# A change to a kernel

A Trainium2 kernel in raw Bass for eight cores. Each change is traced through the code before it is run; then its result is given, and at the end why.

## The inputs

From the reference program:

~~~python
D_MODEL = 2048
BATCH = 2
SEQ = 4096
DEPTH = 1
DEC_BATCH = 4
DEC_SEQ = 2048
MIX_WIDTH = D_MODEL
ATTN_WIDTH = MIX_WIDTH // 2
FOURIER_WIDTH = MIX_WIDTH - ATTN_WIDTH
HEAD_DIM = 128
N_HEADS = ATTN_WIDTH // HEAD_DIM
N_FOURIER_GROUPS = 4
FOURIER_GROUP_DIM = FOURIER_WIDTH // N_FOURIER_GROUPS
ROPE_THETA = 500000.0
ROPE_DIM = HEAD_DIM // 4
DILATED_PATTERNS = ((128, 1), (512, 4), (2048, 16))
QUERY_BLOCK = 128
RMS_EPS = 1e-6
IN_WIDTH = 4 * ATTN_WIDTH + 2 * FOURIER_WIDTH
def setup_inputs(seed: int = 0) -> dict:
    key = jax.random.key(seed)
    ks = jax.random.split(key, 8)
    nrm = jax.random.normal
    f32 = jnp.float32
    return {
        'x_prompt': nrm(ks[0], (BATCH, SEQ, D_MODEL), f32),
        'x_sample': nrm(ks[1], (DEC_BATCH, DEC_SEQ, D_MODEL), f32),
        'rms_gain': 1.0 + 0.02 * nrm(ks[2], (DEPTH, D_MODEL), f32),
        'w_in': nrm(ks[3], (DEPTH, D_MODEL, IN_WIDTH), f32) * (D_MODEL ** -0.5),
        'q_norm_gain': 1.0 + 0.02 * nrm(ks[4], (DEPTH, HEAD_DIM), f32),
        'k_norm_gain': 1.0 + 0.02 * nrm(ks[5], (DEPTH, HEAD_DIM), f32),
        'w_fourier': nrm(ks[6], (DEPTH, N_FOURIER_GROUPS, FOURIER_GROUP_DIM, FOURIER_GROUP_DIM), f32) * (FOURIER_GROUP_DIM ** -0.5),
        'w_out': nrm(ks[7], (DEPTH, MIX_WIDTH, D_MODEL), f32) * (MIX_WIDTH ** -0.5),
    }
~~~

## The kernel

This version passes the check below. Parts that the changes do not touch are left out, as marked.

~~~python
import math
from contextlib import ExitStack
import numpy as np
import ml_dtypes
import concourse.bass as bass
import concourse.mybir as mybir
from concourse.bass_utils import run_bass_kernel_spmd
F32 = mybir.dt.float32
BF16 = mybir.dt.bfloat16
AF = mybir.ActivationFunctionType
ALU = mybir.AluOpType
NT = 2048
DM = 2048
EPS = 1e-6
ATT_SCALE = 128 ** -0.5
BF = ml_dtypes.bfloat16
NXQ = 6
NW = 5
# ... lines 19 to 37 stand in the diff
X_SQUARES = {X_FROM[b] + i: 8 * b + 2 * i for b in X_FROM for i in range(4)}
X_ROOT = {X_FROM[b] + 4: b for b in X_FROM}
X_LOADS = {0: [(1, 2), (1, 3), (2, 0), (2, 1)], 8: [(2, 2), (2, 3), (3, 0), (3, 1)],
# ... lines 41 to 43 left out
class Item:
    def __init__(self, unit, sub, where, b):
        self.unit = unit
        self.kind, self.idx, _ = UNITS[unit]
        self.where, self.b = where, b
        self.own = where == "own"
# ... lines 50 to 55 stand in the diff
        if u < 4 or wheres == ("oth",):
            if i == 0:
                items += [Item(u + j, sub, wheres[0], b) for b in range(4) for j in range(4) for sub in range(2)]
        else:
            items += [Item(u, sub, where, b) for sub in range(2) for where in wheres
                      for b in range(N_TOKEN_BLOCKS[where])]
    n_act = n_dve = n_qk = n_ot = 0
    ot_stores = [0] * NO
    seen = set()
    for n, it in enumerate(items):
        it.n = n
        it.first = it.unit not in seen
# ... lines 68 to 85 left out
ITEMS, OT_STORES, N_EV = make_items()
N_QK = sum(it.qk for it in ITEMS)
FIRST_QK = min(it.n for it in ITEMS if it.qk)
AFTER_QK = max(it.n for it in ITEMS if it.qk) + 5
FIRST_U_OWN = min(it.n for it in ITEMS if it.kind == "u" and it.own)
QK_FREED = [it.freed[1] for it in ITEMS if it.qk]
def group_after(it):
# ... lines 93 to 103 stand in the diff
N_BLOCKS = 24
N_GROUPS = 8
MASK_ROW = "LLLLRRRRLabababR"
MASK_SECOND = {"LabR": 128 * len(MASK_ROW), "abab": 128 * len(MASK_ROW) + 512}
MASK_COLS = 128 * len(MASK_ROW) + 1024
def score_blocks():
# ... lines 110 to 112 left out
    for g, d, residues, j0 in parts:
        nq = 16 // d
        for parity in range(2):
            pieces, kinds = [], ""
            for n, r in enumerate(residues):
                js = range(j0, j0 + 4) if d < 16 else [0]
                for i in range(nq + 1):
# ... lines 120 to 124 left out
                    c0 = 128 * (mine[0] - j0) + 128 * n
# ... lines 126 to 128 left out
            blocks.append(dict(group=g, d=d, r=residues[0], pieces=pieces, first=parity == 0 and d < 16,
                               last=parity == 1 and d != 4,
                               mask=MASK_SECOND[kinds] if d == 4 else 128 * MASK_ROW.index(kinds)))
    return blocks
def columns(t, p):
    c0, ncol = p["c0"], p["ncol"]
    if p["d"] == 4:
        return t[:].rearrange("p (j m) -> p j m", j=4)[:, :, c0 // 4:(c0 + ncol) // 4]
    return t[:, c0:c0 + ncol]
def queries(q, q16, p):
# ... lines 139 to 141 left out
    if p["d"] == 16:
        return q16[:, q0:q0 + ncol]
# ... lines 144 to 153 stand in the diff
SLICES = [(1, 2, 16, 16), (1025, 2, 16, 16), (0, 4, 0, 8), (2, 4, 8, 8)]
NG = 4
def build(debug=False):
    nc = bass.Bass("TRN2", target_bir_lowering=False)
    def D(name, shape, dt, kind="ExternalInput"):
        return nc.dram_tensor(name, shape, dt, kind=kind).ap()
    x_own = D("x_own", [NT, DM], F32)
    x_t = D("x_t", [N_XB, 4, 128, 2048], F32)
    rms_g = D("rms_g", [128, 16], F32)
    w_in = D("w_in", [24, 128, 4096], F32)
    qg = D("qg", [128, 1], F32)
    kg = D("kg", [128, 1], F32)
    w_f = D("w_f", [4, 256, 256], F32)
    w_out = D("w_out", [DM, DM], F32)
    ident_d = D("ident", [128, 128], BF16)
    ones_d = D("ones", [128, 128], BF16)
    onesf_d = D("onesf", [128, 128], F32)
    pswap_d = D("pswap", [128, 128], BF16)
    rope_d = D("rope", [2, 32, 1024 + NT], F32)
    masks_d = D("masks", [128, MASK_COLS], BF16)
    dft_d = D("dft", [128, 48, 512], BF16)
    csm_d = D("csm", [128, 4, 2, 256], BF16)
# ... lines 176 to 182 stand in the diff
    UOS = D("UOS", [8, 128, NT], BF16, kind="Internal")
    US = D("US", [32, 128, 1024], BF16, kind="Internal")
    with ExitStack() as st:
        sem = lambda name: st.enter_context(nc.semaphore(name))
        def SB(stack, name, shape, dt):
            return stack.enter_context(nc.sbuf_tensor("sb_" + name, shape, dt))
        def PS(stack, name, shape, dt):
            return stack.enter_context(nc.psum_tensor("ps_" + name, shape, dt))
        def SBn(stack, name, n, shape, dt):
            return [SB(stack, "%s%d" % (name, i), shape, dt) for i in range(n)]
        def PSn(stack, name, n, shape, dt):
            return [PS(stack, "%s%d" % (name, i), shape, dt) for i in range(n)]
        ident = SB(st, "ident", [128, 128], BF16)
        ones = SB(st, "ones", [128, 128], BF16)
        pswap = SB(st, "pswap", [128, 128], BF16)
        qg_t = SB(st, "qg_t", [128, 1], F32)
        kg_t = SB(st, "kg_t", [128, 1], F32)
# ... lines 200 to 206 stand in the diff
                with ExitStack() as s3:
                    xq = SBn(s3, "xq", NXQ, [128, 4, 512], F32)
                    sqb = SBn(s3, "sqb", 2, [128, 2, 512], F32)
                    xacc = SBn(s3, "xacc", 2, [128, 512], F32)
                    onesf = SB(s3, "onesf", [128, 128], F32)
                    g16 = SB(s3, "g16", [128, 16], F32)
                    rstd = SBn(s3, "rstd", 2, [128, 512], F32)
                with ExitStack() as s3:
                    cosT = SB(s3, "cosT", [32, 1024 + NT], F32)
                    sinT = SB(s3, "sinT", [32, 1024 + NT], F32)
# ... lines 217 to 220 left out
            with ExitStack() as s2:
                with ExitStack() as s3:
# ... lines 223 to 226 left out
                    p0 = SB(s3, "p0", [128, 1], F32)
                    fg = SBn(s3, "fg", 2, [128, 4096], BF16)
                    csm = SB(s3, "csm", [128, 4, 2, 256], BF16)
                    wfb = SB(s3, "wfb", [128, 4, 2, 256], BF16)
                    fx = SBn(s3, "fx", 2, [128, 2, 128], BF16)
                    ug = SBn(s3, "ug", NG, [128, 2, 256], BF16)
                    Gm = SB(s3, "Gm", [128, 4, 4, 2, 256], BF16)
            with ExitStack() as s2:
                pacc = PSn(s2, "pacc", NA, [128, 512], F32)
                pss = PSn(s2, "pss", 2, [128, 512], F32)
# ... lines 237 to 271 stand in the diff
                    yo = SBn(s2, "yo", NX, [128, 512], F32)
                    py = PSn(s2, "py", 4, [128, 512], F32)
        d_c = sem("d_c")
        d_xq = [sem("d_xq%d" % i) for i in range(NXQ)]
        d_w = [sem("d_w%d" % i) for i in range(NW)]
        d_rope = sem("d_rope")
        d_uo = [sem("d_uo%d" % i) for i in range(2)]
# ... lines 279 to 285 stand in the diff
        d_TB = [sem("d_TB%d" % i) for i in range(2)]
        d_ur = [sem("d_ur%d" % i) for i in range(4)]
        d_mf = sem("d_mf")
# ... lines 289 to 301 left out
        s_evA = sem("s_evA")
        s_evD = sem("s_evD")
# ... lines 304 to 306 left out
        s_rs = sem("s_rs")
        s_ppq = sem("s_ppq")
# ... lines 309 to 323 stand in the diff
        s_mixA = sem("s_mixA")
        s_gm = sem("s_gm")
# ... lines 326 to 331 left out
        s_fe = sem("s_fe")
        s_fq = sem("s_fq")
        s_p0 = sem("s_p0")
        s_g = sem("s_g")
        s_ug = sem("s_ug")
# ... lines 337 to 356 left out
        def sp_store_group(h, g):
            for k in range(16):
                n = 16 * g + k
                h.wait_ge(s_ug, n + 1)
                h.dma_start(out=US[2 * k:2 * k + 2, :, 256 * g:256 * g + 256].rearrange("t p c -> p t c"),
                            in_=ug[n % NG][:]).then_inc(d_ug[n % NG], 16)
        def sp_store_block(h, it):
            tsl = slice(512 * it.b, 512 * it.b + 512)
            if it.qk:
                h.wait_ge(s_rot, it.q + 1)
            else:
                h.wait_ge(s_evA, it.freed[1])
            src = ot[it.ot][:]
            if it.kind == "q":
                h.dma_start(out=QS[it.head, :, tsl], in_=src).then_inc(d_ot[it.ot], 16)
            elif it.kind == "ga":
                h.dma_start(out=GAS[it.head, :, tsl], in_=src).then_inc(d_ot[it.ot], 16)
            elif it.kind == "gf":
# ... lines 375 to 389 stand in the diff
                    sp_load_x(h, block, quarter)
                if n == FIRST_QK:
# ... lines 392 to 394 left out
                if n == AFTER_QK:
                    h.wait_ge(s_rot, N_QK)
                    h.dma_start(out=csm[:], in_=csm_d).then_inc(d_csm, 16)
                if n < len(ITEMS):
                    it = ITEMS[n]
                    if it.own and it.kind == "u" and it.b == 0:
                        if it.head == 0:
                            h.wait_ge(s_acc, FIRST_U_OWN)
                            sp_load_uo(h, 0)
                        if it.head + 1 < 8:
                            sp_load_uo(h, it.head + 1)
                    if not it.qk and not (it.own and it.kind == "u"):
                        sp_store_block(h, it)
# ... lines 408 to 424 stand in the diff
                h.wait_ge(s_po, 8 * (i - 1))
            at = {16: 16 * i, 8: 16 * i - 8 * (i - 2)}[n]
            h.dma_start(out=TB[i % 2][:, 0:n, :], in_=dft_d[:, at:at + n, :]).then_inc(d_TB[i % 2], 16)
        def sp_load_ur(h, q):
            at = (16 + 8 * q) % 32
            to = (urO if q < 2 else urE)[:, at % 16:at % 16 + 8, :]
            h.dma_start(out=to, in_=US[at:at + 8].rearrange("t p c -> p t c")).then_inc(d_ur[q], 16)
        def sp_program(h):
            for quarter in range(4):
                sp_load_x(h, 0, quarter)
            h.dma_start(out=ident[:], in_=ident_d).then_inc(d_c, 16)
# ... lines 436 to 442 left out
            h.wait_ge(d_w[0], 16)
            sp_load_x(h, 1, 0)
# ... lines 445 to 450 stand in the diff
            for o in range(NO):
# ... lines 452 to 475 stand in the diff
            sp_load_TB(h, 2)
            sp_load_TB(h, 3)
# ... lines 478 to 491 left out
                h.wait_ge(d_yo[i], 16 * 16)
        def pool_load_unit(h, u):
# ... lines 494 to 500 stand in the diff
            if k == 0:
                return
# ... lines 503 to 507 left out
        def pool_rotate(h, it):
            p = it.q % NS
            at = 512 * it.b + (1024 if it.own else 0)
            tsl = slice(at, at + 512)
            h.wait_ge(s_evD, it.freed[1])
            h.wait_ge(d_rope, 32)
            h.tensor_tensor(out=t1[p][:], in0=ot[it.ot][0:32, :], in1=cosT[:, tsl], op=ALU.mult).then_inc(s_t1, 1)
            h.wait_ge(s_t1, it.q + 1)
            h.wait_ge(s_t2, it.q + 1)
            h.tensor_tensor(out=ot[it.ot][0:32, :], in0=t1[p][:], in1=t2[p][:], op=ALU.add).then_inc(s_rot, 1)
        def pool_fold_odd(h, ct):
            f = fg[ct % 2]
            h.wait_ge(s_fs, ct + 1)
            if ct >= 2:
                h.wait_ge(s_g, 16 * (ct // 2))
            h.tensor_tensor(out=f[:, 2049:3072], in0=ud[:, 1:1024], in1=ud[:, 2047:1024:-1], op=ALU.add)
            h.tensor_tensor(out=f[:, 3072:4096], in0=ud[:, 0:1024], in1=ud[:, 2048:1024:-1],
                            op=ALU.subtract).then_inc(s_fq, 1)
        def pool_program(h):
# ... lines 527 to 533 left out
            loaded = 4
            for n in range(len(ITEMS) + 2):
                if n in X_SQUARES:
                    pool_x_sum(h, X_SQUARES[n])
                    pool_x_sum(h, X_SQUARES[n] + 1)
                if n == 12:
                    pool_load_unit(h, loaded)
                    loaded += 1
                if n < len(ITEMS) and n == last_item(ITEMS[n].unit) and loaded < len(UNITS):
                    pool_load_unit(h, loaded)
                    loaded += 1
                if n == AFTER_QK:
                    h.wait_ge(s_rot, N_QK)
                    h.dma_start(out=wfb[:], in_=w_f.rearrange("g (c p) e -> p g c e", p=128)).then_inc(d_wf, 16)
                if n == FIRST_U_OWN:
                    h.wait_ge(s_acc, FIRST_U_OWN)
                    h.memset(us[:, NT:NT + 1], 0.0)
                    h.memset(ud[:, NT:NT + 1], 0.0)
# ... lines 552 to 559 left out
            h.wait_ge(s_evD, N_EV["dve"])
            h.wait_ge(s_evA, N_EV["act"])
            for o in range(NO):
                h.wait_ge(d_ot[o], 16 * OT_STORES[o])
            for k in range(NG):
                h.wait_ge(d_ug[k], 16 * 64 // NG)
            h.wait_ge(s_fq, 8)
            for hd in range(8 + 1):
                if hd < 8:
                    h.wait_ge(d_hq[hd % 2], 16 * (hd // 2 + 1))
                    if hd >= 1:
                        h.wait_ge(s_sc, N_BLOCKS * hd)
                    h.tensor_copy(out=q16[:].rearrange("p (r m) -> p r m", r=16),
                                  in_=qT[hd % 2][:].rearrange("p (m r) -> p r m", r=16)).then_inc(s_q16, 1)
# ... lines 574 to 580 stand in the diff
            for g in range(4):
                if g == 2:
                    h.wait_ge(s_mixF, 32)
                wt = wo01 if g < 2 else wo23
                for hh in range(2):
                    c0 = 512 * g + 256 * hh
                    l0 = 512 * (g % 2) + 256 * hh
                    h.dma_start(out=wt[:, :, l0:l0 + 256],
                                in_=w_out[:, c0:c0 + 256].rearrange("(c p) n -> p c n", p=128)).then_inc(d_wo[g], 16)
# ... lines 590 to 594 left out
        def pe_wait_free(h, it):
            before = ITEMS[it.n - NA]
            if before.freed[0] == "act":
                h.wait_ge(s_evA, before.freed[1])
            else:
                h.wait_ge(s_evD, before.freed[1])
        def pe_item(h, it):
            a = it.n % NA
# ... lines 603 to 608 stand in the diff
            block = BLOCK0[it.where] + it.b
# ... lines 610 to 617 stand in the diff
            h.wait_ge(d_csm, 16)
            h.wait_ge(d_wf, 16)
            h.wait_ge(s_ln, N_QK)
            h.wait_ge(s_t2, N_QK)
            for k, (g, s, ck) in enumerate(GM_PIECES):
# ... lines 623 to 629 left out
        def pe_group(h, g):
            h.wait_ge(s_fe, 2 * g + 2)
            h.wait_ge(s_fq, 2 * g + 2)
            h.wait_ge(s_p0, 2 * (2 * g + 2))
            h.wait_ge(s_Gm, len(GM_PIECES))
            for k in range(16):
                n = 16 * g + k
                if n >= 4:
                    h.wait_ge(s_ug, n - 3)
# ... lines 639 to 646 left out
                m.then_inc(s_g, 1)
        def pe_proj(h):
            pe_x_sum(h, 0)
            for n in range(len(ITEMS) + 2):
# ... lines 651 to 668 left out
                if n >= 2 and ITEMS[n - 2].qk:
                    it = ITEMS[n - 2]
                    q = it.q
                    h.wait_ge(s_evD, it.freed[1])
# ... lines 673 to 689 stand in the diff
            block = BLOCKS[b]
            if b == 0:
                h.wait_ge(d_hk[sl], 16 * (hd // 2 + 1))
# ... lines 693 to 705 stand in the diff
        def pe_wait_group(h, hd, group):
# ... lines 707 to 748 stand in the diff
                for e in range(8):
                    n = 8 * i + e
                    if n >= 8:
                        h.wait_ge(s_mixF, n - 7)
                    for k in range(k_tiles):
# ... lines 754 to 757 left out
                        m = h.matmul(po[n % 8][:], lhsT=rows[:, (tile + k) % 16, 128 * e:128 * e + 128], rhs=TB[i % 2][:, k, :],
# ... lines 759 to 762 left out
            for n in range(64):
                g, t = n // 16, n % 16
                wt = wo01 if g < 2 else wo23
                l0 = 512 * (g % 2)
                if t == 0:
                    h.wait_ge(d_wo[g], 32)
# ... lines 769 to 775 stand in the diff
        def act_x_square(h, m):
            n = m // 2
# ... lines 778 to 786 left out
        def act_x_root(h, block):
# ... lines 788 to 793 left out
            h.activation(out=rstd[block % 2][:], in_=rstd[block % 2][:], func=AF.Exp, scale=-0.5).then_inc(s_xr, 1)
        def act_group(h, g):
            for k in range(16):
                n = 16 * g + k
                h.wait_ge(s_g, n + 1)
                if n >= NG:
                    h.wait_ge(d_ug[n % NG], 16 * (n // NG))
                h.copy(out=ug[n % NG][:], in_=pg[n % 4][:].rearrange("p (t c) -> p t c", t=2)).then_inc(s_ug, 1)
        def act_proj(h):
# ... lines 803 to 805 left out
            for n in range(len(ITEMS) + 1):
                if n < len(ITEMS):
# ... lines 808 to 814 left out
                    if n == FIRST_U_OWN:
                        for k, (g, s, ck) in enumerate(GM_PIECES):
                            h.wait_ge(s_gm, k + 1)
                            h.copy(out=Gm[:, g, s, ck, :], in_=pg[k % 4][:, 0:256]).then_inc(s_Gm, 1)
                    h.wait_ge(s_acc, n + 1)
                    if it.qk:
                        if it.q >= NS:
                            h.wait_ge(s_pss, it.q - NS + 1)
                        h.activation(out=sq[it.q % NS][:], in_=pacc[a][:], func=AF.Square).then_inc(s_sq, 1)
                    elif not (it.own and it.kind == "u"):
                        if it.ot_before:
                            h.wait_ge(d_ot[it.ot], 16 * it.ot_before)
                        if it.kind in "vu":
                            h.copy(out=ot[it.ot][:], in_=pacc[a][:]).then_inc(s_evA, 1)
                        else:
                            h.activation(out=ot[it.ot][:], in_=pacc[a][:], func=AF.Silu).then_inc(s_evA, 1)
# ... lines 831 to 835 left out
                if n >= 1 and ITEMS[n - 1].qk:
                    q = ITEMS[n - 1].q
                    h.wait_ge(s_pss, q + 1)
                    if q >= NS:
                        h.wait_ge(s_evD, QK_FREED[q - NS])
                    h.activation(out=rs[q % NS][:], in_=pss[q % 2][:], func=AF.Ln, scale=1.0 / 128,
                                 bias=EPS).then_inc(s_ln, 1)
                    h.wait_ge(s_ln, q + 1)
# ... lines 844 to 870 stand in the diff
                                 scale=-1.0).then_inc(s_reD, 1)
        def dve_x_pair(h, m):
# ... lines 873 to 891 left out
        def dve_fold(h, it):
            ct, blk = it.head, slice(512 * it.b, 512 * it.b + 512)
            h.wait_ge(s_acc, it.n + 1)
            if it.b == 0:
                h.wait_ge(d_uo[ct % 2], 16 * (ct // 2 + 1))
                if ct >= 1:
                    h.wait_ge(s_fq, ct)
                    h.wait_ge(s_p0, 2 * ct)
                    h.wait_ge(s_fe, ct)
# ... lines 901 to 903 left out
            m.then_inc(s_evD, 1)
# ... lines 905 to 908 left out
            h.wait_ge(s_evD, it.freed[1])
# ... lines 910 to 916 left out
            if ct >= 2:
                h.wait_ge(s_g, 16 * (ct // 2))
            h.wait_ge(d_c, 128)
            h.tensor_scalar(out=p0[:], in0=ud[:, 1024:1025], scalar1=minus_e, scalar2=None,
                            op0=ALU.mult).then_inc(s_p0, 1)
# ... lines 922 to 931 left out
            h.tensor_scalar(out=x[:, 1, 0:1], in0=fp[:, 512:513], scalar1=other_half, scalar2=None,
                            op0=ALU.mult).then_inc(s_fe, 1)
            h.wait_ge(s_p0, 2 * ct + 1)
            h.scalar_tensor_tensor(out=f[:, 2048:2049], in0=ud[:, 0:1], scalar=other_half, in1=p0[:],
                                   op0=ALU.mult, op1=ALU.add).then_inc(s_p0, 1)
        def dve_proj(h):
# ... lines 938 to 941 left out
            for n in range(len(ITEMS) + 2):
# ... lines 943 to 949 left out
                if n >= 1 and n - 1 < len(ITEMS) and ITEMS[n - 1].qk:
                    it = ITEMS[n - 1]
                    h.wait_ge(s_rs, it.q + 1)
                    if it.ot_before:
                        h.wait_ge(d_ot[it.ot], 16 * it.ot_before)
                    h.scalar_tensor_tensor(out=ot[it.ot][:], in0=pacc[it.n % NA][:],
                                           scalar=(qg_t if it.kind == "q" else kg_t)[:], in1=rs[it.q % NS][:],
                                           op0=ALU.mult, op1=ALU.mult).then_inc(s_evD, 1)
                if n >= 2 and ITEMS[n - 2].qk:
                    it = ITEMS[n - 2]
                    at = 512 * it.b + (1024 if it.own else 0)
                    tsl = slice(at, at + 512)
                    h.wait_ge(s_ppq, it.q + 1)
                    h.wait_ge(d_rope, 32)
                    if it.q >= NS:
# ... lines 965 to 977 stand in the diff
            bank = group % 2
            h.wait_ge(s_pv, N_BLOCKS * hd + b + 1)
            done = N_GROUPS * hd + group
# ... lines 981 to 992 stand in the diff
                            op=ALU.add).then_inc(s_aN, 1)
            h.tensor_tensor(out=vD, in0=pden[bank][:].rearrange("p (j m) -> p j m", j=4), in1=vD,
# ... lines 995 to 1010 stand in the diff
                    h.tensor_tensor(out=accN[hd % 2][:, cols], in0=accN[hd % 2][:, cols], in1=accD[hd % 2][:, cols],
                                    op=ALU.mult).then_inc(s_nD, 1)
            h.wait_ge(d_mf, 16)
            for i, (col, step, tile, k_tiles) in enumerate(SLICES):
# ... lines 1015 to 1021 stand in the diff
                h.wait_ge(d_xr[n % NX], 16 * (n // NX + 1))
                if n >= NX:
                    h.wait_ge(d_yo[n % NX], 16 * (n // NX))
                h.tensor_tensor(out=yo[n % NX][:], in0=py[n % 4][:], in1=xr[n % NX][:], op=ALU.add).then_inc(s_yo, 1)
# ... lines 1026 to 1035 left out
def _rope_tables(pos):
    half = 16
# ... lines 1038 to 1044 left out
def _dft_tables(kind):
    N = 2048 if kind == "S" else 4096
    first = 2048 if kind == "B" else 0
    def angle(n, k):
        return 2.0 * np.pi * ((n[:, None] * k[None, :]) % N).astype(np.float64) / N
    half, full = np.arange(512, dtype=np.int64), np.arange(1024, dtype=np.int64)
    out = []
    for col, step, tile, k_tiles in SLICES:
# ... lines 1053 to 1065 left out
def _csm_table(kind):
    S = 2048 if kind == "S" else 4096
    scale = 1.0 / math.sqrt(S * 256.0)
# ... lines 1069 to 1075 left out
def _sgn_table(kind):
    e = 1.0 if kind == "S" else -1.0
    own = 0.0 if kind == "S" else 1.0
# ... lines 1079 to 1093 left out
        block = np.concatenate([one[c] for c in kinds], axis=1)
# ... lines 1095 to 1100 left out
    if kind not in _CONST_CACHE:
# ... lines 1102 to 1104 left out
def make_in_maps(x_prompt, x_sample, rms_gain, w_in, q_norm_gain, k_norm_gain, w_fourier, w_out):
    ident = np.eye(128, dtype=np.float32).astype(BF)
# ... lines 1107 to 1112 left out
    shared = dict(
        rms_g=np.ascontiguousarray(rms_gain[0].reshape(16, 128).T),
        w_in=np.ascontiguousarray(w_in[0].reshape(16, 128, 24, 256).transpose(2, 1, 0, 3)).reshape(24, 128, 4096),
# ... lines 1116 to 1119 left out
        ident=ident, ones=ones, onesf=np.ones((128, 128), dtype=np.float32), pswap=psw,
# ... lines 1121 to 1123 left out
    for c in range(8):
        if c < 4:
            b, half = c // 2, c % 2
# ... lines 1127 to 1159 left out
~~~

## The check

Each version is built for the chip and then run in the instruction-level simulator with its race detector on. The run must end, and the outputs must be finite and agree with the reference within bounds. A version can fail by a data race, a semaphore race, a deadlock, NaN or inf, wrong values, a read of memory that it has not written, or a refusal by the build. The simulator fills memory that was never written with NaN and refuses most reads of bytes that still belong to an earlier tile. The race detector takes semaphore waits and drains, with what follows from them, as order. Queue order serves between TensorE's matmuls and transposes, except in the row-tile case below; on another engine it does not order a compute instruction's write after an earlier compute instruction's read, whatever the distance. It also counts as data races, when nothing orders them, two engines on one PSUM bank and 32-partition quadrant, reads included; two matmuls from different row tiles of one tiling mode into one bank and quadrant; and two Pool instructions in which different Q7 cores both read or both write the same 16 partitions, the cores being counted from each operand's start partition. A wait on an engine's compute instruction covers its earlier compute instructions. Most reads of SBUF or PSUM bytes last written under another tensor's name are refused, padding included.

## Change 1, to the kernel above

~~~diff
--- before.py
+++ after.py
@@ -19,19 +19,20 @@
 NA = 4
 NS = 3
 NO = 5
-NP = 4
+NP = 6
+NPS = 4
 NX = 4
 N_XB = 10
 BLOCK0 = {"own": 0, "oth": 4, "halo": 8}
 UNITS = ([("v", i, ("own",)) for i in range(4)]
          + [("ga", i, ("own",)) for i in range(4)]
          + [("u", i, ("oth",)) for i in range(4)]
-         + [("gf", i, ("own",)) for i in range(2)]
+         + [("gf", i, ("own",)) for i in range(3)]
          + [("q", i, ("own",)) for i in range(4)]
          + [("k", i, ("halo", "own")) for i in range(4)]
          + [("v", i, ("halo",)) for i in range(4)]
          + [("u", i, ("own",)) for i in range(4)]
-         + [("gf", i, ("own",)) for i in range(2, 4)])
+         + [("gf", i, ("own",)) for i in range(3, 4)])
 W_COL = {"q": 0, "k": 4, "v": 8, "ga": 12, "u": 16, "gf": 20}
 N_TOKEN_BLOCKS = {"own": 4, "oth": 4, "halo": 2}
 X_FROM = {1: 0, 2: 8, 3: 16, 4: 34, 5: 46, 6: 66, 7: 74, 8: 96, 9: 104}
@@ -50,6 +51,10 @@
         self.sub = sub
         self.head = 2 * self.idx + sub
         self.qk = self.kind in ("q", "k")
+        if self.kind == "v":
+            self.half = self.idx // 2
+            self.pair = unit - self.idx % 2
+            self.tile = 2 * (self.idx % 2) + sub
 def make_items():
     items = []
     for u, (kind, i, wheres) in enumerate(UNITS):
@@ -93,11 +98,19 @@
     if it.own and it.sub == 0 and it.b == 3:
         if it.kind == "u" and it.idx >= 1:
             return it.idx - 1
-        if it.kind == "gf" and it.idx == 2:
+        if it.kind == "gf" and it.idx == 3:
             return 3
     return None
+LAST_GROUP = max(it.n for it in ITEMS if group_after(it) is not None)
+def stored_before(n):
+    out = [0] * NO
+    for it in ITEMS[:n]:
+        if not (it.kind == "u" and it.own):
+            out[it.ot] = it.ot_before + (2 if it.kind in "kv" and not it.own else 1)
+    return out
 def last_item(unit):
-    return max(it.n for it in ITEMS if it.unit == unit)
+    pair = unit - UNITS[unit][1] % 2
+    return max(it.n for it in ITEMS if it.unit == unit or it.kind == "v" and it.pair == pair)
 def last_of_block(block):
     return max(it.n for it in ITEMS if it.where == "oth" and BLOCK0["oth"] + it.b == block)
 VBASE = {1: 0, 4: 17, 16: 37}
@@ -144,10 +157,6 @@
     r, m0 = q0 // 512, q0 % 512 // 4
     return q16[:].rearrange("p (j r m) -> p r j m", j=4, r=4)[:, r, :, m0:m0 + ncol // 4]
 BLOCKS = score_blocks()
-N_VT = 9
-VT_ORDER = sorted({(p["v"], p["first_key"], p["d"]) for b in BLOCKS for p in b["pieces"]})
-VT_GROUPS = [VT_ORDER[8 * g:8 * g + 8] for g in range(N_VT)]
-VT_AFTER = {2 * g + 5: g for g in range(N_VT)}
 ROW_SET = [0] * 4 + [1] * 4 + [0] * 4 + [1] * 4 + [2] * 8 + [3] * 8
 PADDED = {4: 0, 12: 1}
 GM_PIECES = [(g, s, ck) for g in range(4) for s in range(4) for ck in range(2)]
@@ -176,7 +185,7 @@
     sgn_d = D("sgn", [128, 4], F32)
     y = D("y", [NT, DM], F32, kind="ExternalOutput")
     KS = D("KS", [8, 128, 4096], BF16, kind="Internal")
-    VS = D("VS", [8, 128, 4096], BF16, kind="Internal")
+    VR = D("VR", [2, 4096, 512], BF16, kind="Internal")
     QS = D("QS", [8, 128, NT], BF16, kind="Internal")
     GAS = D("GAS", [8, 128, NT], BF16, kind="Internal")
     GFS = D("GFS", [8, 128, NT], BF16, kind="Internal")
@@ -200,7 +209,7 @@
         sgn = SB(st, "sgn", [128, 4], F32)
         with ExitStack() as sA:
             hTa = SB(sA, "hTa", [128, 16, NT], BF16)
-            wbf = SBn(sA, "wbf", NW, [128, 16, 256], BF16)
+            wbf = SB(sA, "wbf", [128, NW, 16, 256], BF16)
             ot = SBn(sA, "ot", NO, [128, 512], BF16)
             with ExitStack() as s2:
                 hTb = SB(s2, "hTb", [128, 16, 1024], BF16)
@@ -237,35 +246,36 @@
                 ppq = PSn(s2, "ppq", 2, [128, 512], F32)
                 pg = [pss[0], pss[1], ppq[0], ppq[1]]
         with ExitStack() as sM:
-            mixT = SB(sM, "mixT", [128, 16, NT], BF16)
+            mixA = SB(sM, "mixA", [128, 8, NT], BF16)
             TB0 = SB(sM, "TB0", [128, 16, 512], BF16)
             with ExitStack() as s2:
-                qT, kT, vT, Vd = [], [], [], []
-                for i in range(2):
-                    qT.append(SB(s2, "qT%d" % i, [128, NT], BF16))
-                    kT.append(SB(s2, "kT%d" % i, [128, 4096], BF16))
-                    vT.append(SB(s2, "vT%d" % i, [128, 4096], BF16))
-                    Vd.append(SB(s2, "Vd%d" % i, [128, 69, 128], BF16))
+                VA = SBn(s2, "VA", 2, [128, 32, 256], BF16)
+                accN = SBn(s2, "accN", 2, [128, NT], F32)
+                accD1 = SB(s2, "accD1", [128, NT], F32)
                 gaT = SB(s2, "gaT", [128, NT], BF16)
                 q16 = SB(s2, "q16", [128, NT], BF16)
                 PT = SBn(s2, "PT", NP, [128, 512], BF16)
-                accN = SBn(s2, "accN", 2, [128, NT], F32)
-                accD = SBn(s2, "accD", 2, [128, NT], F32)
                 mk = SB(s2, "mk", [128, MASK_COLS], BF16)
-                psc = PSn(s2, "psc", 2, [128, 512], F32)
+                VB0 = SB(s2, "VB0", [128, 37, 256], BF16)
+                kT0 = SB(s2, "kT0", [128, 4096], BF16)
+                qT0 = SB(s2, "qT0", [128, NT], BF16)
+                accD0 = SB(s2, "accD0", [128, NT], F32)
+                VB = [VB0, SB(s2, "VB1", [128, 37, 256], BF16)]
+                kT = [kT0, SB(s2, "kT1", [128, 4096], BF16)]
+                qT = [qT0, SB(s2, "qT1", [128, NT], BF16)]
+                accD = [accD0, accD1]
+                psc = PSn(s2, "psc", NPS, [128, 512], F32)
                 pnum = PSn(s2, "pnum", 2, [128, 512], F32)
                 pden = PSn(s2, "pden", 2, [128, 512], F32)
-                pvt = PSn(s2, "pvt", 2, [128, 8, 128], BF16)
             with ExitStack() as sCD:
+                mixF = SB(sCD, "mixF", [128, 8, NT], BF16)
                 with ExitStack() as s2:
+                    urE = SB(s2, "urE", [128, 16, 1024], BF16)
+                    SB(s2, "over_PT", [128, NP * 512 + MASK_COLS], BF16)
                     urO = SB(s2, "urO", [128, 16, 1024], BF16)
-                    urE = SB(s2, "urE", [128, 16, 1024], BF16)
-                    po = PSn(s2, "po", 8, [128, 512], F32)
-                with ExitStack() as s2:
-                    SB(s2, "over_urO", [128, 16, 1024], BF16)
-                    SB(s2, "over_urE", [128, 16, 1024], BF16)
                     TB = [TB0, SB(s2, "TB1", [128, 16, 512], BF16)]
                     wo01 = SB(s2, "wo01", [128, 16, 1024], BF16)
+                    po = PSn(s2, "po", 8, [128, 512], F32)
                 with ExitStack() as s2:
                     wo23 = SB(s2, "wo23", [128, 16, 1024], BF16)
                     xr = SBn(s2, "xr", NX, [128, 512], F32)
@@ -279,7 +289,9 @@
         d_ot = [sem("d_ot%d" % i) for i in range(NO)]
         d_ug = [sem("d_ug%d" % i) for i in range(NG)]
         d_mk = sem("d_mk")
-        d_hv = [sem("d_hv%d" % i) for i in range(2)]
+        d_v1 = [sem("d_v1%d" % i) for i in range(2)]
+        d_v4 = [sem("d_v4%d" % i) for i in range(2)]
+        d_v16 = [sem("d_v16%d" % i) for i in range(2)]
         d_hk = [sem("d_hk%d" % i) for i in range(2)]
         d_hq = [sem("d_hq%d" % i) for i in range(2)]
         d_ga = sem("d_ga")
@@ -309,15 +321,12 @@
         s_t1 = sem("s_t1")
         s_t2 = sem("s_t2")
         s_rot = sem("s_rot")
-        s_vt = sem("s_vt")
-        s_vd = sem("s_vd")
         s_q16 = sem("s_q16")
         s_sc = sem("s_sc")
         s_pt = sem("s_pt")
         s_pv = sem("s_pv")
         s_aN = sem("s_aN")
         s_aD = sem("s_aD")
-        s_aD0 = sem("s_aD0")
         s_lnD = sem("s_lnD")
         s_reD = sem("s_reD")
         s_nD = sem("s_nD")
@@ -375,15 +384,19 @@
                 h.dma_start(out=GFS[it.head, :, tsl], in_=src).then_inc(d_ot[it.ot], 16)
             elif it.kind == "u":
                 h.dma_start(out=UOS[it.head, :, tsl], in_=src).then_inc(d_ot[it.ot], 16)
+            elif it.kind == "v":
+                at = 512 * it.b + 128 * it.tile + (1024 if it.own else 0)
+                h.dma_start(out=VR[it.half, at:at + 128, :], in_=src).then_inc(d_ot[it.ot], 16)
+                if not it.own:
+                    h.dma_start(out=VR[it.half, at + 3072:at + 3200, :], in_=src).then_inc(d_ot[it.ot], 16)
             else:
-                T = KS if it.kind == "k" else VS
                 if it.own:
                     at = 1024 + 512 * it.b
-                    h.dma_start(out=T[it.head, :, at:at + 512], in_=src).then_inc(d_ot[it.ot], 16)
+                    h.dma_start(out=KS[it.head, :, at:at + 512], in_=src).then_inc(d_ot[it.ot], 16)
                 else:
-                    h.dma_start(out=T[it.head, :, tsl], in_=src).then_inc(d_ot[it.ot], 16)
+                    h.dma_start(out=KS[it.head, :, tsl], in_=src).then_inc(d_ot[it.ot], 16)
                     at = 3072 + 512 * it.b
-                    h.dma_start(out=T[it.head, :, at:at + 512], in_=src).then_inc(d_ot[it.ot], 16)
+                    h.dma_start(out=KS[it.head, :, at:at + 512], in_=src).then_inc(d_ot[it.ot], 16)
         def sp_proj(h):
             for n in range(len(ITEMS) + 2):
                 for block, quarter in X_LOADS.get(n, []):
@@ -408,17 +421,48 @@
                     g = group_after(it)
                     if g is not None:
                         sp_store_group(h, g)
+                    if n == LAST_GROUP:
+                        sp_load_first_head(h)
                 if n >= 2 and ITEMS[n - 2].qk:
                     sp_store_block(h, ITEMS[n - 2])
+        def sp_load_first_head(h):
+            h.wait_ge(s_fq, 8)
+            h.wait_ge(s_fe, 8)
+            h.wait_ge(s_p0, 16)
+            h.wait_ge(s_g, 64)
+            for o, stores in enumerate(stored_before(FIRST_U_OWN)):
+                h.wait_ge(d_ot[o], 16 * stores)
+            sp_load_head(h, 0)
+            h.dma_start(out=mk[:], in_=masks_d).then_inc(d_mk, 16)
+            sp_load_v1(h, 0)
+            sp_load_v4(h, 0)
         def sp_load_head(h, hd):
             sl = hd % 2
             if hd >= 2:
-                h.wait_ge(s_vt, N_VT * (hd - 1))
                 h.wait_ge(s_sc, N_BLOCKS * (hd - 1))
                 h.wait_ge(s_q16, hd - 1)
-            h.dma_start(out=vT[sl][:], in_=VS[hd]).then_inc(d_hv[sl], 16)
             h.dma_start(out=kT[sl][:], in_=KS[hd]).then_inc(d_hk[sl], 16)
             h.dma_start(out=qT[sl][:], in_=QS[hd]).then_inc(d_hq[sl], 16)
+        def v_rows(pair, first, n):
+            c0 = 256 * (pair % 2)
+            return VR[pair // 2, first:first + n, c0:c0 + 256]
+        def sp_load_v1(h, pair):
+            if pair >= 2:
+                h.wait_ge(s_pv, 2 * N_BLOCKS * (pair - 1))
+            h.dma_start(out=VB[pair % 2][:, 0:17, :], in_=v_rows(pair, 960, 2176).rearrange("(i p) c -> p i c", p=128)
+                        ).then_inc(d_v1[pair % 2], 16)
+        def sp_load_v4(h, pair):
+            for i in range(5):
+                h.dma_start(out=VB[pair % 2][:, 17 + i:37:5, :],
+                            in_=v_rows(pair, 768 + 512 * i, 512).rearrange("(p r) c -> p r c", r=4)
+                            ).then_inc(d_v4[pair % 2], 16)
+        def sp_load_v16(h, pair):
+            if pair >= 2:
+                h.wait_ge(s_pv, 2 * N_BLOCKS * (pair - 1))
+            for i in range(2):
+                h.dma_start(out=VA[pair % 2][:, i:32:2, :],
+                            in_=v_rows(pair, 2048 * i, 2048).rearrange("(p r) c -> p r c", r=16)
+                            ).then_inc(d_v16[pair % 2], 16)
         def sp_load_TB(h, i):
             first, step, tile, n = SLICES[i]
             if i >= 2:
@@ -445,6 +489,7 @@
             sp_load_x(h, 1, 1)
             sp_proj(h)
             h.wait_ge(s_acc, len(ITEMS))
+            sp_load_v16(h, 0)
             h.wait_ge(s_rot, N_QK)
             h.wait_ge(s_evD, N_EV["dve"])
             h.wait_ge(s_evA, N_EV["act"])
@@ -452,24 +497,30 @@
                 h.wait_ge(d_ot[o], 16 * OT_STORES[o])
             for k in range(NG):
                 h.wait_ge(d_ug[k], 16 * 64 // NG)
-            h.wait_ge(s_fq, 8)
-            h.dma_start(out=mk[:], in_=masks_d).then_inc(d_mk, 16)
-            sp_load_head(h, 0)
             h.dma_start(out=gaT[:], in_=GAS[0]).then_inc(d_ga, 16)
             for hd in range(8):
                 if hd + 1 < 8:
                     sp_load_head(h, hd + 1)
+                if hd % 2 == 0 and hd < 6:
+                    pair = hd // 2 + 1
+                    sp_load_v1(h, pair)
+                    sp_load_v4(h, pair)
+                    sp_load_v16(h, pair)
+                if hd == 6:
+                    sp_load_TB(h, 0)
+                    h.wait_ge(s_pv, 6 * N_BLOCKS)
+                    sp_load_ur(h, 0)
                 if hd == 7:
-                    sp_load_TB(h, 0)
-                    h.wait_ge(s_pv, 7 * N_BLOCKS)
-                    sp_load_ur(h, 0)
+                    h.wait_ge(s_sc, 7 * N_BLOCKS)
+                    h.wait_ge(s_q16, 7)
+                    h.wait_ge(s_nD, 4 * 7)
                     sp_load_ur(h, 1)
-                    h.dma_start(out=mixT[:, 8:16, :], in_=GFS.rearrange("c p k -> p c k")).then_inc(d_mf, 16)
                 if hd >= 1:
                     h.wait_ge(s_mixA, hd)
                     h.dma_start(out=gaT[:], in_=GAS[hd]).then_inc(d_ga, 16)
+            h.wait_ge(s_pv, 8 * N_BLOCKS)
+            h.dma_start(out=mixF[:], in_=GFS.rearrange("c p k -> p c k")).then_inc(d_mf, 16)
             h.wait_ge(s_mixA, 8)
-            h.wait_ge(s_pv, 8 * N_BLOCKS)
             sp_load_TB(h, 1)
             sp_load_ur(h, 2)
             sp_load_ur(h, 3)
@@ -494,7 +545,7 @@
             if u >= NW:
                 h.wait_ge(s_acc, last_item(u - NW) + 1)
             kind, i, _ = UNITS[u]
-            h.dma_start(out=wbf[u % NW][:], in_=w_in[W_COL[kind] + i].rearrange("p (c n) -> p c n", c=16)
+            h.dma_start(out=wbf[:, u % NW], in_=w_in[W_COL[kind] + i].rearrange("p (c n) -> p c n", c=16)
                         ).then_inc(d_w[u % NW], 16)
         def pool_x_sum(h, m):
             block, k = m // 8, m % 8
@@ -574,7 +625,7 @@
                 if hd >= 1:
                     h.wait_ge(s_nD, 4 * hd)
                     h.wait_ge(d_ga, 16 * hd)
-                    h.tensor_tensor(out=mixT[:, hd - 1, :], in0=accN[(hd - 1) % 2][:], in1=gaT[:],
+                    h.tensor_tensor(out=mixA[:, hd - 1, :], in0=accN[(hd - 1) % 2][:], in1=gaT[:],
                                     op=ALU.mult).then_inc(s_mixA, 1)
             h.wait_ge(s_mixA, 8)
             h.wait_ge(s_pv, 8 * N_BLOCKS)
@@ -603,6 +654,8 @@
             sl = it.unit % NW
             if it.first:
                 h.wait_ge(d_w[sl], 16 * (it.unit // NW + 1))
+                if it.kind == "v" and it.unit == it.pair:
+                    h.wait_ge(d_w[(it.unit + 1) % NW], 16 * ((it.unit + 1) // NW + 1))
             if it.n >= NA:
                 pe_wait_free(h, it)
             src = tokens(it)
@@ -610,8 +663,14 @@
             for c in range(16):
                 if c % 4 == 0:
                     h.wait_ge(s_h, 4 * block + c // 4 + 1)
-                m = h.matmul(pacc[a][:], lhsT=wbf[sl][:, c, 128 * it.sub:128 * it.sub + 128], rhs=src[:, c, :],
-                             start=c == 0, stop=c == 15)
+                if it.kind == "v":
+                    s0 = it.pair % NW
+                    m = h.matmul(pacc[a][:].rearrange("p (u e) -> p u e", u=2),
+                                 lhsT=src[:, c, 128 * it.tile:128 * it.tile + 128], rhs=wbf[:, s0:s0 + 2, c, :],
+                                 start=c == 0, stop=c == 15)
+                else:
+                    m = h.matmul(pacc[a][:], lhsT=wbf[:, sl, c, 128 * it.sub:128 * it.sub + 128], rhs=src[:, c, :],
+                                 start=c == 0, stop=c == 15)
                 if c == 15:
                     m.then_inc(s_acc, 1)
         def pe_maps(h):
@@ -673,17 +732,6 @@
                     if q >= 2:
                         h.wait_ge(s_t2, q - 1)
                     h.matmul(ppq[q % 2][:], lhsT=pswap[:], rhs=ot[it.ot][:], start=True, stop=True).then_inc(s_ppq, 1)
-        def pe_vtrans(h, hd, g):
-            sl = hd % 2
-            n = N_VT * hd + g
-            if g == 0:
-                h.wait_ge(d_hv[sl], 16 * (hd // 2 + 1))
-            if n >= 2:
-                h.wait_ge(s_vd, n - 1)
-            for j, (vi, k0, d) in enumerate(VT_GROUPS[g]):
-                m = h.transpose(out=pvt[n % 2][:, j, :], in_=vT[sl][:, k0:k0 + 127 * d + 1:d], identity=ident[:])
-                if j == len(VT_GROUPS[g]) - 1:
-                    m.then_inc(s_vt, 1)
         def pe_scores(h, hd, b):
             sl = hd % 2
             n = N_BLOCKS * hd + b
@@ -693,13 +741,13 @@
                 h.wait_ge(d_hq[sl], 16 * (hd // 2 + 1))
             if b == 8:
                 h.wait_ge(s_q16, hd + 1)
-            if n >= 2:
-                h.wait_ge(s_pt, n - 1)
-            h.matmul(psc[n % 2][:], lhsT=ident[:], rhs=mk[:, block["mask"]:block["mask"] + 512], start=True, stop=False)
+            if n >= NPS:
+                h.wait_ge(s_pt, n - NPS + 1)
+            h.matmul(psc[n % NPS][:], lhsT=ident[:], rhs=mk[:, block["mask"]:block["mask"] + 512], start=True, stop=False)
             for k, p in enumerate(block["pieces"]):
                 d, k0 = p["d"], p["first_key"]
                 last = k == len(block["pieces"]) - 1
-                m = h.matmul(columns(psc[n % 2], p), lhsT=kT[sl][:, k0:k0 + 127 * d + 1:d],
+                m = h.matmul(columns(psc[n % NPS], p), lhsT=kT[sl][:, k0:k0 + 127 * d + 1:d],
                              rhs=queries(qT[sl], q16, p), start=False, stop=last)
                 if last:
                     m.then_inc(s_sc, 1)
@@ -707,42 +755,48 @@
             n = N_GROUPS * hd + group - 2
             if n < 0:
                 return
-            b_hd, b_g = n // N_GROUPS, n % N_GROUPS
             h.wait_ge(s_aN, n + 1)
-            if b_g < 4:
-                h.wait_ge(s_aD0, 4 * b_hd + b_g + 1)
-            else:
-                h.wait_ge(s_aD, 4 * b_hd + b_g - 4 + 1)
+            h.wait_ge(s_aD, n + 1)
+        def v_tile(hd, v):
+            cols = slice(128 * (hd % 2), 128 * (hd % 2) + 128)
+            if v < VBASE[16]:
+                return VB[hd // 2 % 2][:, v, cols]
+            return VA[hd // 2 % 2][:, v - VBASE[16], cols]
         def pe_values(h, hd, b):
             n = N_BLOCKS * hd + b
             block = BLOCKS[b]
             bank = block["group"] % 2
             num, den = pnum[bank], pden[bank]
             h.wait_ge(s_pt, n + 1)
-            if b == 0:
-                h.wait_ge(s_vd, N_VT * (hd + 1))
+            if hd % 2 == 0:
+                sl, pairs = hd // 2 % 2, hd // 4 + 1
+                if b == 0:
+                    h.wait_ge(d_v1[sl], 16 * pairs)
+                if b == 8:
+                    h.wait_ge(d_v4[sl], 5 * 16 * pairs)
+                if b == 10:
+                    h.wait_ge(d_v16[sl], 2 * 16 * pairs)
             if block["first"]:
                 pe_wait_group(h, hd, block["group"])
             for k, p in enumerate(block["pieces"]):
-                h.matmul(columns(num, p), lhsT=Vd[hd % 2][:, p["v"], :], rhs=columns(PT[n % NP], p),
+                h.matmul(columns(num, p), lhsT=v_tile(hd, p["v"]), rhs=columns(PT[n % NP], p),
                          start=block["first"] and k == 0, stop=block["last"] and k == len(block["pieces"]) - 1)
             h.matmul(den[:], lhsT=ones[:], rhs=PT[n % NP][:], start=block["first"], stop=block["last"]).then_inc(s_pv, 1)
         def pe_program(h):
             h.wait_ge(d_c, 128)
             pe_proj(h)
             h.wait_ge(d_mk, 16)
-            for g in range(N_VT):
-                pe_vtrans(h, 0, g)
-            for n in range(8 * N_BLOCKS + 2):
+            h.wait_ge(s_evA, N_EV["act"])
+            h.wait_ge(s_evD, N_EV["dve"])
+            h.wait_ge(s_ug, 64)
+            h.wait_ge(s_rot, N_QK)
+            for n in range(8 * N_BLOCKS + 3):
                 if n < 8 * N_BLOCKS:
-                    hd, b = n // N_BLOCKS, n % N_BLOCKS
-                    pe_scores(h, hd, b)
-                    if hd + 1 < 8 and b in VT_AFTER:
-                        pe_vtrans(h, hd + 1, VT_AFTER[b])
-                if n >= 2:
-                    pe_values(h, (n - 2) // N_BLOCKS, (n - 2) % N_BLOCKS)
+                    pe_scores(h, n // N_BLOCKS, n % N_BLOCKS)
+                if n >= 3:
+                    pe_values(h, (n - 3) // N_BLOCKS, (n - 3) % N_BLOCKS)
             h.wait_ge(s_aN, 8 * N_GROUPS)
-            h.wait_ge(s_aD, 8 * 4)
+            h.wait_ge(s_aD, 8 * N_GROUPS)
             for i, (col, step, tile, k_tiles) in enumerate(SLICES):
                 h.wait_ge(d_TB[i % 2], 16 * (i // 2 + 1))
                 rows = urO if tile == 16 else urE
@@ -769,7 +823,7 @@
                 if n >= 4:
                     h.wait_ge(s_yo, n - 3)
                 for c in range(16):
-                    m = h.matmul(py[n % 4][:], lhsT=mixT[:, c, 128 * t:128 * t + 128], rhs=wt[:, c, l0:l0 + 512],
+                    m = h.matmul(py[n % 4][:], lhsT=(mixA if c < 8 else mixF)[:, c % 8, 128 * t:128 * t + 128], rhs=wt[:, c, l0:l0 + 512],
                                  start=c == 0, stop=c == 15)
                     if c == 15:
                         m.then_inc(s_py, 1)
@@ -844,27 +898,17 @@
                     h.activation(out=rs[q % NS][:], in_=rs[q % NS][:], func=AF.Exp, scale=-0.5).then_inc(s_rs, 1)
         def act_program(h):
             act_proj(h)
-            for n in range(8 * N_BLOCKS + 8):
+            for n in range(8 * N_BLOCKS + 9):
                 hd, b = n // N_BLOCKS, n % N_BLOCKS
                 if n < 8 * N_BLOCKS:
                     h.wait_ge(s_sc, n + 1)
                     if n >= NP:
                         h.wait_ge(s_pv, n - NP + 1)
-                    h.activation(out=PT[n % NP][:], in_=psc[n % 2][:], func=AF.Exp, scale=ATT_SCALE).then_inc(s_pt, 1)
-                if 2 <= n < 8 * N_BLOCKS + 2:
-                    hd, b = (n - 2) // N_BLOCKS, (n - 2) % N_BLOCKS
-                    block = BLOCKS[b]
-                    if block["d"] == 1 and block["last"]:
-                        group = block["group"]
-                        h.wait_ge(s_pv, N_BLOCKS * hd + b + 1)
-                        if hd >= 2:
-                            h.wait_ge(s_nD, 4 * (hd - 1))
-                        h.copy(out=accD[hd % 2][:, 512 * group:512 * group + 512],
-                               in_=pden[group % 2][:]).then_inc(s_aD0, 1)
-                if n >= N_BLOCKS + 4 and (n - 4) % N_BLOCKS < 4:
-                    hd, part = (n - 4) // N_BLOCKS - 1, (n - 4) % N_BLOCKS
+                    h.activation(out=PT[n % NP][:], in_=psc[n % NPS][:], func=AF.Exp, scale=ATT_SCALE).then_inc(s_pt, 1)
+                if n >= N_BLOCKS + 5 and (n - 5) % N_BLOCKS < 4:
+                    hd, part = (n - 5) // N_BLOCKS - 1, (n - 5) % N_BLOCKS
                     cols = slice(512 * part, 512 * part + 512)
-                    h.wait_ge(s_aD, 4 * (hd + 1))
+                    h.wait_ge(s_aD, N_GROUPS * (hd + 1))
                     h.activation(out=accD[hd % 2][:, cols], in_=accD[hd % 2][:, cols], func=AF.Ln).then_inc(s_lnD, 1)
                     h.wait_ge(s_lnD, 4 * hd + part + 1)
                     h.activation(out=accD[hd % 2][:, cols], in_=accD[hd % 2][:, cols], func=AF.Exp,
@@ -965,13 +1009,6 @@
                         h.wait_ge(s_rot, it.q - NS + 1)
                     h.tensor_tensor(out=t2[it.q % NS][:], in0=ppq[it.q % 2][0:32, :], in1=sinT[:, tsl],
                                     op=ALU.mult).then_inc(s_t2, 1)
-        def dve_vd(h, hd, g):
-            n = N_VT * hd + g
-            h.wait_ge(s_vt, n + 1)
-            if hd >= 2:
-                h.wait_ge(s_pv, N_BLOCKS * (hd - 1))
-            k = len(VT_GROUPS[g])
-            h.tensor_copy(out=Vd[hd % 2][:, 8 * g:8 * g + k, :], in_=pvt[n % 2][:, 0:k, :]).then_inc(s_vd, 1)
         def dve_group(h, hd, b):
             group, d, r = BLOCKS[b]["group"], BLOCKS[b]["d"], BLOCKS[b]["r"]
             aN, aD = accN[hd % 2], accD[hd % 2]
@@ -981,12 +1018,12 @@
             if d == 1:
                 if hd >= 2:
                     h.wait_ge(s_mixA, hd - 1)
+                    h.wait_ge(s_nD, 4 * (hd - 1))
                 h.tensor_copy(out=aN[:, 512 * group:512 * group + 512], in_=pnum[bank][:]).then_inc(s_aN, 1)
+                h.tensor_copy(out=aD[:, 512 * group:512 * group + 512], in_=pden[bank][:]).then_inc(s_aD, 1)
                 return
             h.wait_ge(s_aN, done)
-            h.wait_ge(s_aD0, 4 * (hd + 1))
-            if group > 4:
-                h.wait_ge(s_aD, 4 * hd + group - 4)
+            h.wait_ge(s_aD, done)
             vN = aN[:].rearrange("p (m j r) -> p r j m", j=4, r=4)[:, r]
             vD = aD[:].rearrange("p (m j r) -> p r j m", j=4, r=4)[:, r]
             h.tensor_tensor(out=vN, in0=pnum[bank][:].rearrange("p (j m) -> p j m", j=4), in1=vN,
@@ -995,16 +1032,12 @@
                             op=ALU.add).then_inc(s_aD, 1)
         def dve_program(h):
             dve_proj(h)
-            for g in range(N_VT):
-                dve_vd(h, 0, g)
             for n in range(8 * N_BLOCKS + 9):
                 hd, b = n // N_BLOCKS, n % N_BLOCKS
-                if hd + 1 < 8 and b in VT_AFTER:
-                    dve_vd(h, hd + 1, VT_AFTER[b])
-                if 2 <= n < 8 * N_BLOCKS + 2 and BLOCKS[(n - 2) % N_BLOCKS]["last"]:
-                    dve_group(h, (n - 2) // N_BLOCKS, (n - 2) % N_BLOCKS)
-                if n >= N_BLOCKS + 5 and (n - 5) % N_BLOCKS < 4:
-                    hd, part = (n - 5) // N_BLOCKS - 1, (n - 5) % N_BLOCKS
+                if 3 <= n < 8 * N_BLOCKS + 3 and BLOCKS[(n - 3) % N_BLOCKS]["last"]:
+                    dve_group(h, (n - 3) // N_BLOCKS, (n - 3) % N_BLOCKS)
+                if n >= N_BLOCKS + 6 and (n - 6) % N_BLOCKS < 4:
+                    hd, part = (n - 6) // N_BLOCKS - 1, (n - 6) % N_BLOCKS
                     cols = slice(512 * part, 512 * part + 512)
                     h.wait_ge(s_reD, 4 * hd + part + 1)
                     h.wait_ge(s_aN, N_GROUPS * (hd + 1))
@@ -1015,7 +1048,7 @@
                 for e in range(8):
                     n = 8 * i + e
                     h.wait_ge(s_po, n + 1)
-                    mix = mixT[:, 8 + e, col:min(col + 512 * step, NT):step]
+                    mix = mixF[:, e, col:min(col + 512 * step, NT):step]
                     h.tensor_tensor(out=mix, in0=po[n % 8][:], in1=mix, op=ALU.mult).then_inc(s_mixF, 1)
             for n in range(64):
                 h.wait_ge(s_py, n + 1)
~~~

### Trace

1. The diff in order:
- NP goes 4 to 6, NPS = 4 is new, and the third gf unit moves ahead of q.
- Item gains half, pair and tile for v. `group_after` moves to gf 3. LAST_GROUP and `stored_before` are new. `last_item` now takes the maximum over a v pair.
- The V transposes go. VS becomes VR, [2, 4096, 512].
- wbf becomes one tensor, [128, NW, 16, 256].
- SBUF is laid out anew (mixA/mixF, VA, VB, over_PT). psc grows to four banks and pvt goes.
- d_hv becomes d_v1, d_v4 and d_v16. s_vt, s_vd and s_aD0 go.
- SP stores v by token rows and loads head 0 early. TB and ur loads move.
- PE v items use tokens as the stationary operand. Values lag scores by three.
- The ACT denominator copy moves to DVE under s_aD.

2. Unit numbers and items. UNITS is v 0-3, ga 4-7, u oth 8-11, gf 12-14, q 15-18, k 19-22, v halo 23-26, u own 27-30, gf 31. Units 0-3 and 8-11 are emitted interleaved, `for b in range(4) for j in range(4) for sub in range(2)`. So n = 0-31 is v, 32-63 ga, 64-95 u oth, 96-119 gf, 120-151 q, 152-199 k, 200-215 v halo, 216-247 u own, 248-255 gf.

3. Does `wbf[:, s0:s0 + 2, c, :]` ever wrap? The pairs start at units 0, 2, 23 and 25, so s0 = 0, 2, 3, 0. The largest slice is 3:5, within NW = 5. The moving operand is [128, 2, 256], 512 columns, one bank. lhsT is 128 tokens. The shapes are legal, and the gf move explains the slots.

4. Are both weights of a pair present? At the pair's first item `h.wait_ge(d_w[(it.unit + 1) % NW], ...)` covers the second unit. For own v, units 0-3 are loaded up front (`loaded = 4`). The slot may be overwritten only after `last_item(u - NW) + 1`, which now counts both units. The reuse is safe.

5. `last_item` has a second user, Pool's trigger: `if n < len(ITEMS) and n == last_item(ITEMS[n].unit) and loaded < len(UNITS)`. How often does it fire for v? Unit 0's last item is n = 25, but last_item(0) is now 27, which belongs to unit 1. So n = 25 does not fire; n = 27 does. Likewise n = 29 does not and n = 31 does. Units 0-3 now yield two loads instead of four.

6. Running the counter. n = 12 loads unit 4, loaded = 5. n = 27 loads 5, n = 31 loads 6. Unit 4 ends at n = 39 and loads 7, n = 47 loads 8, n = 55 loads 9, n = 63 loads 10. Now loaded = 11. Before the change the loads of 8-11 came at n = 31, 39, 47 and 55, and n = 63 brought 12.

7. When is unit 11 loaded? The next trigger is the end of unit 8. Interleaved, its last item is b = 3, j = 0, sub = 1: n = 64 + 24 + 1 = 89. When is unit 11 first used? b = 0, j = 3, sub = 0: n = 70. PE there does `h.wait_ge(d_w[sl], 16 * (it.unit // NW + 1))`: slot 1, value 48. Loads of units 1 and 6 give only 32. So PE at item 70 waits for a DMA that Pool issues at its loop position 89.

8. This is harmless if Pool can run on from 64 to 89 without PE. What stands in between? `if n in X_SQUARES:` calls `pool_x_sum`. X_FROM has 6: 66 and 7: 74, so the positions are 66-69 and 74-77. At 66-69 PE needs only units 8-10, which are loaded, so progress reaches 70.

9. At n = 74 X_SQUARES gives m = 56. Pool runs `pool_x_sum(h, 56)`, k = 0, which returns after at most its printed start, then m = 57, k = 1. The body beyond `if k == 0: return` is left out, as is the place where ACT calls `act_x_square`. The printed names show that the sum of a block's squares is Pool's and the squares are ACT's, with only two sqb buffers to run ahead in, paced by the same X_SQUARES table.

10. Can ACT reach its position 74? Its loop runs `h.wait_ge(s_acc, n + 1)` for every item. At n = 70 it needs s_acc >= 71. PE stopped before its 71st increment, so s_acc stays at 70. ACT never arrives at 74, the squares of block 7 are not made, and Pool stays at 74. The cycle is: PE item 70 on d_w[1], Pool's load at 89, Pool's sum at 74, ACT's squares, s_acc from PE item 70.

11. Does another load path break it? The only other call inside the loop is `if n == 12`, already spent. SP loads no weights. Nothing closes the suspicion.

12. Later loads, briefly: unit k from 8 to 22 would load k + 3, pair 23/24 loads 26 at n = 207, and 30 loads 31. Items 208 and on need 26, which comes only just in time. No second cycle appears there.

13. Remaining places. PSUM in attention: psc 4, pnum 2, pden 2, eight banks of 2 KiB. SBUF in attention: 48 KiB for mixA and TB0, 145 KiB for the rest, plus constants, below 208 KiB.

14. `sp_load_first_head` waits on s_fq, s_fe, s_p0 and s_g, and on d_ot up to FIRST_U_OWN. Does that count mix with later stores? ACT's `h.wait_ge(d_ot[it.ot], 16 * it.ot_before)` holds a slot's next store until the previous one has landed, so it is exact. Whether ug's stores lie under qT0 or accD0 depends on left-out sizes.

15. PT reuse: ACT waits `s_pv, n - NP + 1`; PE values lag three; six slots suffice. psc reuse waits `s_pt, n - NPS + 1`. Bank hand-over waits s_aN and s_aD at n + 1, two groups back. These close.

16. Weighing. The deepest finding is the lost trigger: pairing `last_item` removes two prefetches, so unit 11 is requested at position 89 but needed at 70, with Pool held at 74 by squares that follow item 70. It holds on every schedule and comes early, before any attention code. The one unseen part is the exact waits in the squares path. The forecast is a hang.

Verdict before the run: it deadlocks (chance of passing: 5 in 100).

### Result

The version deadlocked.

~~~text
DeadlockException: Deadlock detected!
simulate(): machine quiescent with 5 timeline(s) still parked — deadlock:
  Core 0: PL waits for DVE, DVE waits for ACT, ACT waits for PE, PE waits for PL.
  Core 0: PL is stuck at I-14425 (EventSemaphore, just before kernel.py:557): s_xh (Sem158) is 56 and must be >= 58. DVE I-12595 (TensorTensor, kernel.py:922) would add 1, but comes 24 instructions after I-12571, where DVE is stuck; 23 more instructions would add to it.
  Core 0: DVE is stuck at I-12571 (EventSemaphore, just before kernel.py:932): s_xr (Sem162) is 6 and must be >= 7. ACT I-10401 (Activation, kernel.py:848) would add 1, but comes 7 instructions after I-10394, where ACT is stuck; 3 more instructions would add to it.
  Core 0: ACT is stuck at I-10394 (EventSemaphore, just before kernel.py:882): s_acc (Sem164) is 70 and must be >= 71. PE I-1563 (Matmult, kernel.py:672) would add 1, but comes 21 instructions after I-1542, where PE is stuck; 185 more instructions would add to it.
  Core 0: PE is stuck at I-1542 (EventSemaphore, just before kernel.py:672): d_w1 (Sem108) is 32 and must be >= 48. PL I-14446 (DMACopy, kernel.py:548) would add 16, but comes 21 instructions after I-14425, where PL is stuck; 4 more instructions would add to it.
  Core 0: SP is stuck at I-15322 (EventSemaphore, just before kernel.py:386): s_evA (Sem165) is 70 and must be >= 71. ACT I-10396 (TensorCopy, kernel.py:882) would add 1, but comes 2 instructions after I-10394, where ACT is stuck; 73 more instructions would add to it.
~~~

## Trying a fix

Steps 5 to 10 found it: PE needs d_w1 48 and has 32, PL stands at s_xh 56, DVE at s_xr 6, ACT at s_acc 70. The changed `last_item` drops one trigger per v pair; the repair must load once for every unit ending at n, halo pairs included.

~~~diff
--- before.py
+++ after.py
@@ -591,7 +591,8 @@
                     pool_load_unit(h, loaded)
                     loaded += 1
-                if n < len(ITEMS) and n == last_item(ITEMS[n].unit) and loaded < len(UNITS):
-                    pool_load_unit(h, loaded)
-                    loaded += 1
+                for u in range(len(UNITS)):
+                    if n == last_item(u) and loaded < len(UNITS):
+                        pool_load_unit(h, loaded)
+                        loaded += 1
                 if n == AFTER_QK:
                     h.wait_ge(s_rot, N_QK)
~~~

Loads 5 and 6 come at n = 27, 7 and 8 at n = 31, so unit 11 is loaded at n = 55, before its use at 70. Later, unit k's end again loads k + 5, with `s_acc` guarding each slot until both units of a pair are done. The remaining risk is the attention code, never reached before: early head 0 loads over the fold buffers, whose sizes are partly left out. Chance of passing: 70 in 100.

The patched version deadlocked.

~~~text
DeadlockException: Deadlock detected!
simulate(): machine quiescent with 5 timeline(s) still parked — deadlock:
  Core 0: PL is stuck at I-15103 (EventSemaphore, just before kernel.py:629): s_nD (Sem183) is 31 and must be >= 32. Everything found on this core that adds to it has run; DVE I-13946 (TensorTensor, kernel.py:1045) is the last in program order.
  Core 0: PE is stuck at I-8619 (EventSemaphore, just before kernel.py:813): d_TB1 (Sem137) is 0 and must be >= 16. SP I-15942 (DMACopy, kernel.py:471) would add 16, but comes 1 instruction after I-15941, where SP is stuck; 1 more instruction would add to it.
  Core 0: DVE is stuck at I-13964 (EventSemaphore, just before kernel.py:1053): s_po (Sem197) is 8 and must be >= 9. PE I-8636 (Matmult, kernel.py:813) would add 1, but comes 17 instructions after I-8619, where PE is stuck; 23 more instructions would add to it.
[cut]
~~~

### A second try, on top of the first

The first fault is gone: all cores of the cycle at `d_w1` have moved on through projection and attention, and another fault that it hid now shows. PL needs `s_nD` 32 and has 31, with no producer left. In `dve_program` the parts of a head are issued at `(n - 6) % N_BLOCKS < 4`. For head 7 these are n = 198 to 201, but `range(8 * N_BLOCKS + 9)` ends at 200, so 4 * 8 - 1 = 31 products are made. The change moved the offset from 5 to 6 and left this bound; ACT's bound went to + 9 with offset 5, and PE's to + 3 with lag 3, which fit. Pool then never makes the eighth `s_mixA`, behind which SP likely holds `sp_load_TB(h, 1)`, hence PE at `d_TB1` and DVE at `s_po`. The cut hides ACT and SP. DVE's range must end one later.

~~~diff
--- before.py
+++ after.py
@@ -1034,5 +1034,5 @@
         def dve_program(h):
             dve_proj(h)
-            for n in range(8 * N_BLOCKS + 9):
+            for n in range(8 * N_BLOCKS + 10):
                 hd, b = n // N_BLOCKS, n % N_BLOCKS
                 if 3 <= n < 8 * N_BLOCKS + 3 and BLOCKS[(n - 3) % N_BLOCKS]["last"]:
~~~

With the bound at + 10 DVE also runs n = 201, part 3 of head 7, so `s_nD` reaches 32, Pool finishes `s_mixA` 8, and SP loads TB1 and the last ur quarters. ACT already supplies `s_reD` 32. No other step matches n = 201, so nothing runs twice. The output phase was not reached before; its new layout under wo23, xr and yo rests on waits partly left out, and is the main risk. Chance of passing: 80 in 100.

The patched version passed the check.

The run confirms both edits together; the loop bound was not tested alone, and the patched version was not run on a chip. It cures both faults and gives up none of the change: each load is again triggered before Pool reaches a wait that hangs on that load, and the added iteration makes the missing product, with waits only for counts that are made. The second forecast's "The output phase was not reached before" is too broad: the message shows `s_po` at 8, so the first slice's matmuls had run; the other three slices and the final projection with `py` were unreached. Where that try says "all cores of the cycle", the cycle in the message is among the engines of core 0. No other printed place shows either slip.

## Why change 1 failed

A deadlock is decided by what an engine must do first: a load placed later in Pool's program than a wait that depends on the load's consumer can never be issued. Before the change each unit had its own last item, so one trigger per unit kept the loads five units ahead.

The second rule is a count: a wait can be met only if the producer's loop makes at least as many increments as the wait asks for. The old offset of 5 fitted the old bound, so every part of head 7 was made.

Both rules come from the code and the messages. A chip would hang as well: the Trainium skill's "Debugging Trainium Hangs" names unsatisfiable semaphore waits as a cause.

The trace in hindsight. The forecast was right. Steps 5 to 7 decided it; their trigger positions and semaphore values recount correctly.

Steps 10 and 16 are false in one link. "ACT's squares" and "held at 74 by squares that follow item 70" omit DVE: Pool waits for `s_xh` from DVE, and DVE for ACT's `s_xr` 7, the root of block 6, which `X_ROOT` puts at 70. What holds DVE is that root, not the squares of block 7. Step 9, on which step 10 builds, guessed that link from left-out lines; the result settles that Pool does stop.

No step ran DVE's loop to its end, so the missing n = 201, which the second run exposed, went unseen.

To carry over. When a helper that also triggers prefetches is redefined to cover a pair, recount every trigger position and each load against its first use. When a software pipeline's lag grows, check that every engine's loop bound still covers its last step.
